# Two-layer trunk with RWKV, LRU and retention mixers and feed-forward blocks

A Trainium2 kernel in raw Bass, and a series of changes to it. Each change is traced through the code, then its result is given.

The kernel carries 512 tokens of 1024 features through four pairs of mixer channels (`PAIRS = 4`), a feed-forward block, a retention layer and a second feed-forward block. Weight chunks stream on the sync queue into a ring of three slots; ScalarE's `split_hi` rounds `raw` into `WH`, VectorE's `split_lo` puts the remainder into `WL`, in the bytes of `raw`, and TensorE forms each product as three matmuls into one of eight PSUM banks. GpSimd adds partial sums and loads the pair tables. Counting semaphores order everything: `raw_loaded0` to `raw_loaded2`, `w_hi` and `w_lo` pass a chunk forward, `chunk_left` lets the load of chunk c go out at c - 1, and `acc_full` and `acc_free` hand each bank between TensorE and VectorE.

## The inputs

The reference program's inputs, by name, type and shape:

~~~text
x: float32 [1, 512, 1024]
norm_mix_pre: float32 [2, 1024]
norm_mix_post: float32 [2, 1024]
norm_ffn_pre: float32 [2, 1024]
norm_ffn_post: float32 [2, 1024]
ffn_w_in: float32 [2, 1024, 4096]
ffn_w_out: float32 [2, 4096, 1024]
ab_w_in: float32 [1, 1024, 2816]
ab_w_out: float32 [1, 1024, 1024]
lru_conv_w: float32 [1, 4, 512]
lru_conv_b: float32 [1, 512]
lru_wa: float32 [1, 8, 64, 64]
lru_ba: float32 [1, 512]
lru_wx: float32 [1, 8, 64, 64]
lru_bx: float32 [1, 512]
lru_lambda: float32 [1, 512]
rwkv_mu: float32 [1, 1792]
rwkv_w0: float32 [1, 512]
rwkv_w2: float32 [1, 64, 512]
rwkv_a0: float32 [1, 512]
rwkv_a2: float32 [1, 64, 512]
rwkv_g2: float32 [1, 128, 512]
rwkv_k_k: float32 [1, 512]
rwkv_k_a: float32 [1, 512]
rwkv_r_k: float32 [1, 512]
rwkv_ln_w: float32 [1, 512]
rwkv_ln_b: float32 [1, 512]
ret_w_in: float32 [1, 1024, 6144]
ret_w_out: float32 [1, 2048, 1024]
~~~

## The kernel

This version passes the check below. Parts that the changes do not touch are left out, as marked.

~~~python
from contextlib import ExitStack
import numpy as np
import concourse.bass as bass
from concourse import mybir
F32 = mybir.dt.float32
F32R = mybir.dt.float32r
ALU = mybir.AluOpType
ACT = mybir.ActivationFunctionType
P = 128
D = 1024
T = 512
KT = D // P
TT = T // P
FF = 4 * D
EPS = 1e-6
C = 64
NCH = T // C
PAIRS = 4
LRU_C = 8.0
LN_EPS = 64e-5
EXP_HALF = float(np.exp(-0.5))
RET_HEADS = 4
RET_DV = 512
CHUNK = 2048
RING = 3
QUARTERS = 4
def in_chunk(pair):
    return 4 * pair if pair else 1
def out_chunk(pair):
    return 7 + 4 * pair if pair + 1 < PAIRS else 16
AG_CHUNKS = [in_chunk(pair) + 2 for pair in range(PAIRS)]
# ... lines 32 to 34 left out
ALL_CHUNKS = FFN1_CHUNK + 8 * QUARTERS
V_NORM = 0
V_MU_LORA = 2 * 4 * KT
V_LAM = V_MU_LORA + 2
V_MIX = V_LAM + PAIRS
V_ONE = V_MIX + 3 * PAIRS
NVEC = V_ONE + 1
# ... lines 42 to 44 left out
NPAIR = P_VEC + 14
K_EYE, K_EYE2, K_HEAD1, K_HEADS = 0, 128, 192, 194
K_D16T, K_D16, K_O, K_LT, K_LE = (322 + 64 * i for i in range(5))
K_RESET = 322 + 64 * 5
NCONST = K_RESET + T
R_COS, R_SIN, R_DECAY = 0, T, 2 * T
NRET = 2 * T + RET_HEADS * T
SERIES = {
# ... lines 53 to 70 left out
SERIES_OF = {name: (group, k, len(names.split())) for group, names in SERIES.items()
# ... lines 72 to 97 left out
    def __init__(self):
        self.n = [0] * 8
    def next(self, b):
        self.n[b] += 1
        return self.n[b]
    def now(self, b):
        return self.n[b]
def trunk_kernel(nc, x, weights, pairs, vectors, const, ret_const, out):
    with ExitStack() as ctx:
        def sb(name, cols, dt=F32):
            return ctx.enter_context(nc.sbuf_tensor(name, [P] + (cols if isinstance(cols, list) else [cols]), dt))
        sems = {}
        def S(name):
            name = SERIES_OF.get(name, (name,))[0]
            if name not in sems:
                sems[name] = ctx.enter_context(nc.semaphore(name))
            return sems[name]
        def nth(name, n):
            if name not in SERIES_OF:
                return S(name), n
            _, place, size = SERIES_OF[name]
            return S(name), (n - 1) * size + place + 1
        h = sb("h", [KT, T])
        f = sb("f", [KT, T])
        XH = sb("XH", [KT, T], F32R)
        XL = sb("XL", [KT, T], F32R)
# ... lines 124 to 138 left out
        ARENA = 88512
# ... lines 140 to 142 left out
            def __init__(self, at=start):
                self.at = at
            def __call__(self, name, cols, dt=F32):
                cols = cols if isinstance(cols, list) else [cols]
                t = nc.alloc_sbuf_tensor_at(name, [P] + cols, dt, offset=self.at)
                self.at += (int(np.prod(cols)) * 4 + 31) // 32 * 32
                assert self.at <= start + ARENA, (name, self.at - start)
                return t
# ... lines 151 to 153 left out
        NORM = norm.at
        ab = Place()
        W = [ab(f"W{i}", T) for i in range(12)]
# ... lines 157 to 166 left out
        AH, AL = ffn("AH", [KT, T], F32R), ffn("AL", [KT, T], F32R)
# ... lines 168 to 171 left out
        BH, BL = re("BH", [4, T], F32R), re("BL", [4, T], F32R)
# ... lines 173 to 176 left out
        bank = [ctx.enter_context(nc.psum_tensor(f"bank{i}", [P, T], F32)) for i in range(8)]
# ... lines 178 to 182 left out
        X = [(XH[:, kt, :], XL[:, kt, :]) for kt in range(KT)]
        A = [(AH[:, kt, :], AL[:, kt, :]) for kt in range(KT)]
        B = [(BH[:, k, :], BL[:, k, :]) for k in range(4)]
        def chunked(t):
            return t[:].rearrange("p (c t) -> p c t", t=C)
        def table(k):
            return cst[:, k:k + C][:, None, :].to_broadcast([P, NCH, C])
        def gain(layer, kind, kt):
            i = V_NORM + (layer * 4 + kind) * KT + kt
            return vec[:, i:i + 1]
        def pv(q, pair):
            return pp[pair % 2][:, q:q + 1]
        def size(c):
            return CHUNK // 2 if c in AG_CHUNKS else CHUNK
        def split_hi(act, c):
            if c < ALL_CHUNKS:
                i, n = c % RING, size(c)
                act.wait_ge(S(f"raw_loaded{i}"), c // RING * 16 + 16)
                nc.scalar.activation(WH[i][:, :n], raw[i][:, :n], ACT.Copy).then_inc(S("w_hi"), 1)
        def split_lo(dve, c):
            if c < ALL_CHUNKS:
                i, n = c % RING, size(c)
                dve.wait_ge(S("w_hi"), c + 1)
                nc.vector.tensor_tensor(WL[i][:, :n], raw[i][:, :n], WH[i][:, :n], ALU.subtract).then_inc(S("w_lo"), 1)
        def chunk_ready(pe, c):
            pe.wait_ge(S("w_lo"), c + 1)
        def wtile(c, row, col, width):
            o = row * width + col
            return WH[c % RING][:, o:o + P], WL[c % RING][:, o:o + P]
        def columns(c, j, rows=KT, width=2 * P):
            return [wtile(c, k, j * P, width) for k in range(rows)]
        def units(pe, use, banks, ws, xs, left=0, tile_ready=None, part=None):
            for b in banks if part is None or part[0] == 0 else ():
                n = use.next(b)
                if n > 1:
                    pe.wait_ge(S(f"acc_free{b}"), n - 1)
            for k, (xh, xl) in enumerate(xs):
                if part is not None and not part[0] <= k < part[1]:
                    continue
                if tile_ready:
                    tile_ready(k)
                for b, w in zip(banks, ws):
                    wh, wl = w[k]
                    first = k == 0 and b == banks[0]
                    mm = pe.matmul(bank[b][:], wh, xh, start=(k == 0), stop=False)
                    if first and left > 0:
                        mm.then_inc(S("chunk_left"), 1)
                    mm = pe.matmul(bank[b][:], wh, xl, start=False, stop=False)
                    if first and left > 1:
                        mm.then_inc(S("chunk_left"), 1)
                    mm = pe.matmul(bank[b][:], wl, xh, start=False, stop=(k == len(xs) - 1))
                    if k == len(xs) - 1:
                        mm.then_inc(S(f"acc_full{b}"), 1)
        def token_sums(pe, b, src, first, last):
            for t in range(TT):
                mm = pe.matmul(bank[b][:, t:t + 1], src[:, t * P:(t + 1) * P], ones1, start=(first and t == 0),
                               stop=(last and t == TT - 1), skip_group_check=True)
            return mm
        def spread(pe, b, src):
            for t in range(TT):
                mm = pe.transpose(bank[b][:, t * P:(t + 1) * P], src[:, t:t + 1].to_broadcast([P, P]), eye)
            return mm
        def pre_sums_pe(pe, m):
            pe.wait_ge(S("hsq_sum_a"), 3 * m + 3)
            token_sums(pe, 4, sum_a, True, False)
            pe.wait_ge(S("hsq_sum_b"), 3 * m + 3)
            token_sums(pe, 4, sum_b, False, True).then_inc(S("pre_sums"), 1)
        def pre_spread_pe(pe, m):
            pe.wait_ge(S("pre_rstd"), m + 1)
            spread(pe, 5, pre_rstd).then_inc(S("pre_spread"), 1)
        def post_norm_pe(pe, m):
            pe.wait_ge(S("fsq_sum_a"), 3 * m + 3)
            token_sums(pe, 4, sum_a, True, False)
            pe.wait_ge(S("fsq_sum_b"), 2 * m + 2)
            token_sums(pe, 4, sum_b, False, False)
            pe.wait_ge(S("fsq"), m * KT + KT)
            token_sums(pe, 4, sq[:, KT - 1, :], False, True).then_inc(S("post_sums"), 1)
            pe.wait_ge(S("post_rstd"), m + 1)
            spread(pe, 5, post_rstd).then_inc(S("post_spread"), 1)
        def x_tiles(pe, m):
            def tile_ready(kt):
                pe.wait_ge(S("x_hi"), m * KT + kt + 1)
                pe.wait_ge(S("x_lo"), m * KT + kt + 1)
            return tile_ready
        def square_f(act, m, kt, use, b):
            act.wait_ge(S(f"acc_free{b}"), use.next(b))
            nc.scalar.activation(sq[:, kt, :], f[:, kt, :], ACT.Square).then_inc(S("fsq"), 1)
        def post_root_act(act, m):
            act.wait_ge(S("post_sums"), m + 1)
            nc.scalar.activation(post_root, bank[4][:, 0:TT], ACT.Sqrt, bias=epsc[:, 0:1],
                                 scale=1.0 / D).then_inc(S("post_root"), 1)
        def h_is_ready(eng, m, kt):
            eng.wait_ge(S("h_odd" if kt % 2 else "h_even"), m * KT // 2 + kt // 2 + 1)
# ... lines 276 to 284 left out
        def pre_root_act(act, m):
            act.wait_ge(S("pre_sums"), m + 1)
            nc.scalar.activation(pre_root, bank[4][:, 0:TT], ACT.Sqrt, bias=epsc[:, 0:1],
                                 scale=1.0 / D).then_inc(S("pre_root"), 1)
        def pre_copy_act(act, m):
            act.wait_ge(S("pre_spread"), m + 1)
            nc.scalar.activation(rB[:], bank[5][:], ACT.Copy).then_inc(S("rb_ready"), 1)
        def x_low(dve, m, layer, kind, kt):
            dve.wait_ge(S("x_hi"), m * KT + kt + 1)
            nc.vector.scalar_tensor_tensor(XL[:, kt, :], h[:, kt, :], gain(layer, kind, kt), XH[:, kt, :],
                                           ALU.mult, ALU.subtract).then_inc(S("x_lo"), 1)
        def pre_sums_dve(dve, m):
            for i in range(3):
                dve.wait_ge(S("hsq"), m * KT + 2 * i + 3)
                if i:
                    dve.wait_ge(S("hsq_sum_a"), 3 * m + i)
                nc.vector.tensor_tensor(sum_a, sum_a if i else sq[:, 0, :], sq[:, 2 * i + 2, :],
                                        ALU.add).then_inc(S("hsq_sum_a"), 1)
        def pre_sums_pool(pool, m):
            for i in range(3):
                pool.wait_ge(S("hsq"), m * KT + 2 * i + 4)
                if i:
                    pool.wait_ge(S("hsq_sum_b"), 3 * m + i)
                nc.gpsimd.tensor_tensor(sum_b, sum_b if i else sq[:, 1, :], sq[:, 2 * i + 3, :],
                                        ALU.add).then_inc(S("hsq_sum_b"), 1)
        def pre_rstd_dve(dve, m):
            dve.wait_ge(S("pre_root"), m + 1)
            nc.vector.reciprocal(pre_rstd, pre_root).then_inc(S("pre_rstd"), 1)
        def post_sum_pool(pool, m):
            for i in range(3):
                pool.wait_ge(S("fsq"), m * KT + 2 * i + 3)
                if i:
                    pool.wait_ge(S("fsq_sum_a"), 3 * m + i)
                nc.gpsimd.tensor_tensor(sum_a, sum_a if i else sq[:, 0, :], sq[:, 2 * i + 2, :],
                                        ALU.add).then_inc(S("fsq_sum_a"), 1)
        def post_sum_dve(dve, m, i):
            dve.wait_ge(S("fsq"), m * KT + 2 * i + 4)
            if i:
                dve.wait_ge(S("fsq_sum_b"), 2 * m + i)
            nc.vector.tensor_tensor(sum_b, sum_b if i else sq[:, 1, :], sq[:, 2 * i + 3, :],
                                    ALU.add).then_inc(S("fsq_sum_b"), 1)
        def add_to_h(ops, kt):
            ops.tensor_tensor(h[:, kt, :], h[:, kt, :], hn[:, kt % 2, :],
                              ALU.add).then_inc(S("h_odd" if kt % 2 else "h_even"), 1)
        def residual_dve(dve, m, post, pre=None):
# ... lines 330 to 332 left out
            for kt in range(KT + 1):
# ... lines 334 to 341 left out
                if kt and pre:
                    x_low(dve, m + 1, *pre, kt - 1)
        def residual_pool(pool, m):
            for kt in range(1, KT, 2):
                pool.wait_ge(S("post_term"), m * KT + kt + 1)
                add_to_h(nc.gpsimd, kt)
        def add_to_f(dve, use, b, m, first):
            n = use.next(b)
            dve.wait_ge(S(f"acc_full{b}"), n)
            if first:
                nc.vector.tensor_copy(f[:, m, :], bank[b][:]).then_inc(S(f"acc_free{b}"), 1)
            else:
                nc.vector.tensor_tensor(f[:, m, :], f[:, m, :], bank[b][:], ALU.add).then_inc(S(f"acc_free{b}"), 1)
# ... lines 355 to 358 left out
                def a_tile(kt):
                    pe.wait_ge(S("a_lo"), done + kt + 1)
# ... lines 361 to 395 left out
        def ffn_dve(dve, use, c0, m, layer):
            dve.wait_ge(S("rb_ready"), m + 1)
            for q in range(QUARTERS):
                done = 8 * QUARTERS * layer + 8 * q
                for j in range(16):
# ... lines 401 to 415 left out
                    else:
                        add_to_f(dve, use, b, j - 8, q == 0)
                        if q == QUARTERS - 1 and j in (12, 14):
                            post_sum_dve(dve, m, j // 2 - 6)
                    if j % 2 == 0 and (q or j):
                        split_lo(dve, c0 + 8 * q + j // 2 + 2)
        UNITS = {"k": (0, 1), "r": (0, 0), "v": (1, 0), "ax": (1, 1), "ag": (2, 0)}
        ROWS = (slice(0, C), slice(C, P))
        def in_bank(name, pair):
            if pair == 0 and name in ("k", "r"):
                return 2 if name == "k" else 3
            return 1 if name in ("r", "ax") else 0
        def in_unit(pe, use, name, pair, part=(0, KT)):
            k, half = UNITS[name]
            c = in_chunk(pair) + k
            new = name in ("k", "v", "ag")
            if new and part[0] == 0:
                chunk_ready(pe, c)
            units(pe, use, [in_bank(name, pair)], [columns(c, half, KT, P if name == "ag" else 2 * P)], X,
                  1 if new and (name != "k" or pair == 0) else 0, part=part)
        def in_evac(dve, use, name, pair):
            b = in_bank(name, pair)
            n = use.next(b)
            dve.wait_ge(S(f"acc_full{b}"), n)
            if pair:
                dve.wait_ge(*nth({"r": "r_mixed", "k": "k_mixed", "v": "v_mixed", "ax": "lru_in",
                                  "ag": "ya_ready"}[name], pair))
            dst = {"r": Ur[:, 1:], "k": Uk[:, 1:], "v": Uv[:, 1:], "ax": Uax[:, 3:], "ag": Uag[:]}[name]
            nc.vector.tensor_tensor(dst, bank[b][:], rB[:], ALU.mult).then_inc(S(f"acc_free{b}"), 1)
            dve.wait_ge(S(f"acc_free{b}"), n)
        def by_chunk(pe, b, lhsT, rhs, signal, left=0):
            for c in range(NCH):
                cols = slice(c * C, (c + 1) * C)
                for rows in ROWS:
                    mm = pe.matmul(bank[b][rows, cols], lhsT[rows, cols], rhs[rows, :] if rhs is eye2 else rhs[rows, cols],
                                   start=True, stop=True)
                    if left and c == 0 and rows is ROWS[0]:
                        mm.then_inc(S("chunk_left"), 1)
            mm.then_inc(S(signal), 1)
        def head_sums(pe, b, src, signal):
            for t in range(TT):
                mm = pe.matmul(bank[b][:, 2 * t:2 * t + 2], src[:, t * P:(t + 1) * P], head1,
                               start=(t == 0), stop=(t == TT - 1), skip_group_check=True)
            mm.then_inc(S(signal), 1)
        def head_spread(pe, b, src, signal):
            for t in range(TT):
                for j, rows in enumerate(ROWS):
                    mm = pe.matmul(bank[b][rows, t * P:(t + 1) * P],
                                   src[:, 2 * t + j:2 * t + j + 1].to_broadcast([P, C]), eye,
                                   start=True, stop=True)
            mm.then_inc(S(signal), 1)
        def out_bank(m, pair):
            return m % 4 if pair == PAIRS - 1 else (m + 1) % 2
        def y_tile(pe, pair):
            def ready(k):
                pe.wait_ge(S("yb_lo" if k else "ya_lo"), pair + 1)
            return ready
        def out_units(pe, use, pair):
            c = out_chunk(pair)
            chunk_ready(pe, c)
            y = pair % 2
            ws = [[wtile(c, k, m * P, D) for k in range(2)] for m in range(KT)]
            ys = [(yH[y][:, k, :], yL[y][:, k, :]) for k in range(2)]
            if pair == PAIRS - 1:
                units(pe, use, range(4), ws[:4], ys, 0, y_tile(pe, pair))
            for m in range(4 if pair == PAIRS - 1 else 0, KT):
                units(pe, use, [out_bank(m, pair)], [ws[m]], ys, 1 if m == 0 else 0, y_tile(pe, pair) if m == 0 else None)
        def front_pe(pe, use, p):
            def need(*names):
                for name in names:
                    pe.wait_ge(*nth(name, p + 1))
            def was(*names):
                for name in names:
                    pe.wait_ge(*nth(name, p))
            def low_ranks():
                w = pp[p % 2]
                pe.wait_ge(S(f"pp_loaded{p % 2}"), 16 * (p // 2) + 16)
                pe.matmul(bank[3][:], w[0:C, P_W2A2:P_W2A2 + P], lora[0:C, :], start=True, stop=True).then_inc(S("lin_w"), 1)
                pe.matmul(bank[4][:], w[C:P, P_W2A2:P_W2A2 + P], lora[C:P, :], start=True, stop=True).then_inc(S("lin_a"), 1)
            if p == 0:
                in_unit(pe, use, "k", 0)
                pe.wait_ge(S("const_loaded"), 16)
                pre_spread_pe(pe, 0)
                in_unit(pe, use, "r", 0)
                in_unit(pe, use, "v", 0)
                pe.wait_ge(S("lora_ready"), 2)
                pe.wait_ge(S("acc_free2"), use.now(2))
                pe.wait_ge(S("acc_free3"), use.now(3))
                low_ranks()
                need("kk_sq")
                head_sums(pe, 6, W[7], "kk_sum")
                in_unit(pe, use, "ax", 0)
                need("kk_inv")
                head_spread(pe, 5, kkinv, "kk_spread")
            else:
                if p < PAIRS:
                    low_ranks()
                was("ys")
                pe.matmul(bank[5][:], heads, Zt[:], start=True, stop=True).then_inc(S("y_sum"), 1)
                if p < PAIRS:
                    in_unit(pe, use, "k", p, (0, 3))
                was("yc_sq")
                head_sums(pe, 6, ARK, "y_var")
                if p < PAIRS:
                    in_unit(pe, use, "k", p, (3, KT))
                was("ln_inv")
                head_spread(pe, 7, lninv, "ln_spread")
                if p < PAIRS:
                    in_unit(pe, use, "r", p, (0, 4))
                    need("kk_sq")
                    head_sums(pe, 6, W[7], "kk_sum")
                    in_unit(pe, use, "r", p, (4, KT))
                    need("kk_inv")
                    was("yc")
                    head_spread(pe, 5, kkinv, "kk_spread")
                    in_unit(pe, use, "v", p)
            if p < PAIRS:
                need("rk_ready")
                if p:
                    was("yn")
                pe.matmul(bank[7][:], heads, W[3][:], start=True, stop=True).then_inc(S("rk_sum"), 1)
                pe.matmul(bank[2][:], pp[p % 2][:, P_G2:P_G2 + P], gate_in[:], start=True, stop=True).then_inc(S("lin_g"), 1)
                if p:
                    in_unit(pe, use, "ax", p)
                in_unit(pe, use, "ag", p)
                need("lru_in", "decay_rate", "iclr")
                pe.wait_ge(S("gate_blocks"), 4 * p + 4)
                pe.matmul(bank[3][:], BDa[:], lax[:], start=True, stop=True).then_inc(S("gate_r"), 1)
                pe.matmul(bank[4][:], BDx[:], lax[:], start=True, stop=True).then_inc(S("gate_i"), 1)
            if p:
                out_units(pe, use, p - 1)
        def chunks_pe(pe, use, p):
            def need(*names):
                for name in names:
                    pe.wait_ge(*nth(name, p + 1))
            need("z_ready", "b_ready", "kk_spread")
            by_chunk(pe, 5, W[6], W[5], "azb_t", 1)
            by_chunk(pe, 6, W[5], W[6], "azb")
            need("bonus")
            by_chunk(pe, 7, W[5], eye2, "z_turned")
            need("g_out")
            by_chunk(pe, 2, W[2], eye2, "v_turned")
            need("nt", "nn", "lru_r", "lru_i")
            by_chunk(pe, 3, W[0], W[1], "m2")
            by_chunk(pe, 4, W[1], W[0], "m2_t")
            need("z_by_token")
            by_chunk(pe, 7, W[7], W[5], "azk_t")
            need("v_by_token")
            by_chunk(pe, 2, W[7], Rd, "ark_t")
            need("m2_s", "m2_ts")
            by_chunk(pe, 3, W[10], W[9], "m4")
            by_chunk(pe, 4, W[9], W[10], "m4_t")
            need("e1", "o")
            by_chunk(pe, 6, W[9], W[4], "e2")
            need("azk", "v_by_token")
            by_chunk(pe, 5, W[8], Vt, "x2")
            need("m4_s", "e2_s", "ark")
            by_chunk(pe, 2, W[11], W[5], "e4")
            need("m4_ts")
            by_chunk(pe, 3, W[3], W[11], "m8")
            by_chunk(pe, 7, W[7], eye2, "k_turned")
            need("m8_s", "e4_s")
# ... lines 578 to 624 left out
        def front_act(act, use, p):
            def need(*names):
                for name in names:
                    act.wait_ge(*nth(name, p + 1))
            def was(*names):
                for name in names:
                    act.wait_ge(*nth(name, p))
            def evac(name, dst, b, ready, func=ACT.Copy, **kw):
                need(name)
                nc.scalar.activation(dst[:], bank[b][:], func, **kw).then_inc(S(ready), 1)
            if p:
                was("y_heads")
                nc.scalar.activation(Zt[:], bank[2][:], ACT.Copy).then_inc(S("ys"), 1)
            if p < PAIRS:
                act.wait_ge(S(f"pp_loaded{p % 2}"), 16 * (p // 2) + 16)
                evac("lin_w", W[3], 3, "decay_rate", ACT.Sigmoid, bias=pv(Q_W0, p))
                evac("lin_a", W[4], 4, "iclr", ACT.Sigmoid, bias=pv(Q_A0, p))
# ... lines 642 to 662 left out
            if p < PAIRS:
# ... lines 664 to 676 left out
                nc.scalar.activation(Uag[:], Uag[:], ACT.Gelu_apprx_tanh).then_inc(S("gelu"), 1)
                split_hi(act, 4 * p + 5)
                need("ya_ready")
                nc.scalar.activation(yH[p % 2][:, 0, :], Bt[:], ACT.Copy).then_inc(S("ya_hi"), 1)
        def chunks_act(act, use, p):
            def need(*names):
                for name in names:
                    act.wait_ge(*nth(name, p + 1))
            def evac(name, dst, b, ready):
                need(name)
                nc.scalar.activation(dst[:], bank[b][:], ACT.Copy).then_inc(S(ready), 1)
            evac("z_turned", Zt, 7, "z_by_token")
            evac("v_turned", Vt, 2, "v_by_token")
            evac("m2", W[9], 3, "m2_s")
            evac("m4", W[11], 3, "m4_s")
            evac("x2", X2, 5, "x2_s")
            evac("m8", W[8], 3, "m8_s")
            need("ya_lo")
            evac("k_turned", Kt, 7, "k_by_token")
            evac("b_turned", Bt, 5, "b_by_token")
            evac("po", W[1], 2, "po_s")
            evac("yz", W[10], 3, "yz_s")
            evac("yx", W[11], 7, "yx_s")
            evac("w1", W[7], 3, "w1_s")
            if p == PAIRS - 1:
                split_hi(act, FFN0_CHUNK + 1)
        MIXES = {"k": (Uk, W[1], 1), "r": (Ur, W[0], 0), "v": (Uv, W[2], 2)}
        def shift_mix(dve, p, name):
            U, dst, k = MIXES[name]
            mu = V_MIX + k * PAIRS + p
            nc.vector.tensor_tensor(mixdiff[:], U[:, 0:T], U[:, 1:T + 1], ALU.subtract).then_inc(S(name + "_diff"), 1)
            dve.wait_ge(S(name + "_diff"), p + 1)
            nc.vector.scalar_tensor_tensor(dst[:], mixdiff[:], vec[:, mu:mu + 1], U[:, 1:T + 1], ALU.mult,
                                           ALU.add).then_inc(S(name + "_mixed"), 1)
        def front_dve(dve, use, p):
            def need(*names):
                for name in names:
                    dve.wait_ge(*nth(name, p + 1))
            def was(*names):
                for name in names:
                    dve.wait_ge(*nth(name, p))
            def conv():
                nc.vector.tensor_scalar(lax[:], Uax[:, 0:T], pv(Q_CW, p), pv(Q_CB, p), ALU.mult, ALU.add).then_inc(S("conv"), 1)
                for k in range(1, 4):
                    dve.wait_ge(S("conv"), 3 * p + k)
                    nc.vector.scalar_tensor_tensor(lax[:], Uax[:, k:k + T], pv(Q_CW + k, p), lax[:], ALU.mult,
                                                   ALU.add).then_inc(S("lru_in" if k == 3 else "conv"), 1)
            def normalized():
                was("ln_spread", "yc")
                nc.vector.tensor_tensor(O[:], Vt[:], bank[7][:], ALU.mult).then_inc(S("yn"), 1)
                was("yn")
                nc.vector.tensor_scalar(O[:], O[:], pv(Q_LNW, p - 1), pv(Q_LNB, p - 1), ALU.mult,
                                        ALU.add).then_inc(S("y_affine"), 1)
                was("y_affine", "bonus")
                nc.vector.tensor_tensor(O[:], O[:], bonus[:], ALU.add).then_inc(S("y_bonus"), 1)
                was("y_bonus", "g_out")
                nc.vector.tensor_tensor(Zt[:], O[:], gout[:], ALU.mult).then_inc(S("yb_ready"), 1)
            def yb_low():
                was("yb_ready", "yb_hi")
                nc.vector.tensor_tensor(yL[(p - 1) % 2][:, 1, :], Zt[:], yH[(p - 1) % 2][:, 1, :],
                                        ALU.subtract).then_inc(S("yb_lo"), 1)
            def head_centred():
                was("ys", "y_sum")
                nc.vector.scalar_tensor_tensor(Vt[:], bank[5][:], -1.0 / C, Zt[:], ALU.mult,
                                               ALU.add).then_inc(S("yc"), 1)
            def head_inverse():
                was("ln_root")
                nc.vector.reciprocal(lninv[:], lnroot[:]).then_inc(S("ln_inv"), 1)
            if p == PAIRS:
                head_centred()
                head_inverse()
                normalized()
                yb_low()
                split_lo(dve, FFN0_CHUNK + 1)
                return
            if p:
                head_centred()
            else:
                for name in "krv":
                    in_evac(dve, use, name, p)
                    shift_mix(dve, p, name)
            need("decay_rate")
            nc.vector.tensor_tensor_scan(W[5][:], cst[:, K_RESET:K_RESET + T], W[3][:], 0.0, ALU.mult,
                                         ALU.add).then_inc(S("cumlog"), 1)
            need("cumlog")
            nc.vector.tensor_tensor(W[6][:], W[5][:], W[3][:], ALU.subtract).then_inc(S("cumlog_before"), 1)
# ... lines 763 to 792 left out
                                           ALU.mult).then_inc(S("z_ready"), 1)
            nc.vector.tensor_tensor(mixdiff[:], W[11][:], W[4][:], ALU.mult).then_inc(S("b_plain"), 1)
            need("b_plain")
            nc.vector.tensor_tensor(W[6][:], mixdiff[:], W[9][:], ALU.mult).then_inc(S("b_ready"), 1)
            if p:
                yb_low()
                in_evac(dve, use, "v", p)
                need("b_ready")
                shift_mix(dve, p, "v")
            need("rk_sum", "v_mixed")
            nc.vector.tensor_tensor(bonus[:], W[2][:], bank[7][:], ALU.mult).then_inc(S("bonus"), 1)
            split_lo(dve, 4 * p + 3)
            dve.wait_ge(S("blocks_zero"), 2)
            if p:
                was("gate_i")
            for dst, k in ((BDa, P_WA), (BDx, P_WX)):
                for j, rows in enumerate(ROWS):
                    nc.vector.tensor_copy(dst[rows, j * C:(j + 1) * C],
                                          pp[p % 2][rows, k:k + C]).then_inc(S("gate_blocks"), 1)
            in_evac(dve, use, "ax", p)
            conv()
            in_evac(dve, use, "ag", p)
            need("lru_i", "lru_in")
            nc.vector.tensor_tensor(Bt[:], Bt[:], lax[:], ALU.mult).then_inc(S("lru_iu"), 1)
            if p:
                for m in range(4):
                    add_to_f(dve, use, out_bank(m, p - 1), m, p == 1)
            need("lru_a", "lru_root")
            nc.vector.scalar_tensor_tensor(Kt[:], ARB[:], 1.0, Kt[:], ALU.add, ALU.mult).then_inc(S("lru_scale"), 1)
            need("lru_scale", "lru_iu")
            nc.vector.tensor_tensor(Kt[:], Kt[:], Bt[:], ALU.mult).then_inc(S("lru_drive"), 1)
            split_lo(dve, 4 * p + 4)
            if p:
                for m in range(4, 6):
# ... lines 827 to 836 left out
        def chunks_dve(dve, use, p):
            def need(*names):
                for name in names:
                    dve.wait_ge(*nth(name, p + 1))
            def add(dst, a, b, name, ready):
                need(name)
                nc.vector.tensor_tensor(dst[:], a[:], bank[b][:], ALU.add).then_inc(S(ready), 1)
            def masked(dst, b, k, name, ready):
                need(name)
                nc.vector.tensor_tensor(chunked(dst), chunked(bank[b]), table(k), ALU.mult).then_inc(S(ready), 1)
            def copied(dst, b, name, ready):
                need(name)
                nc.vector.tensor_copy(dst[:], bank[b][:]).then_inc(S(ready), 1)
            masked(W[0], 5, K_D16T, "azb_t", "nt")
            masked(W[1], 6, K_D16, "azb", "nn")
# ... lines 852 to 874 left out
            for c in range(NCH - 1):
                cols = slice(c * C, (c + 1) * C)
                dve.wait_ge(S("state_full"), (NCH - 1) * p + c + 1)
                nc.vector.tensor_scalar(W[3][:, cols], bank[3 + c % 2][:, cols], PC[:, c:c + 1], None,
                                        ALU.mult).then_inc(S("state"), 1)
            split_lo(dve, 4 * p + 5)
        def chunks_pool(pool, p):
            pool.wait_ge(*nth("nt", p + 1))
            nc.gpsimd.tensor_tensor(chunked(W[4]), chunked(W[0]), table(K_EYE2), ALU.add).then_inc(S("e1"), 1)
            pool.wait_ge(*nth("e2_s", p + 1))
            pool.wait_ge(*nth("po_ts", p + 1))
            nc.gpsimd.tensor_tensor(chunked(W[4]), chunked(W[9]), table(K_EYE2), ALU.add).then_inc(S("ipt"), 1)
        def front_pool(pool, p):
            if p and p + 1 < PAIRS:
                pool.wait_ge(*nth("y_affine", p))
                pool.dma_start(pp[(p + 1) % 2][:], pairs[p + 1]).then_inc(S(f"pp_loaded{(p + 1) % 2}"), 16)
        def mixers_ab(eng, use, front, chunks):
            for p in range(PAIRS):
                front(eng, use, p)
                chunks(eng, use, p)
            front(eng, use, PAIRS)
        def last_out_pe(pe, use):
            post_norm_pe(pe, 0)
        def last_out_act(act, use):
            for m in range(KT):
                square_f(act, 0, m, use, out_bank(m, PAIRS - 1))
            post_root_act(act, 0)
        def last_out_dve(dve, use):
            for m in range(KT):
                add_to_f(dve, use, out_bank(m, PAIRS - 1), m, False)
                if m in (4, 6):
                    post_sum_dve(dve, 0, m // 2 - 2)
        def ab_uses(use):
            for j in range(2):
                use.next(j)
            for p in range(PAIRS):
                for name in UNITS:
                    use.next(in_bank(name, p))
                for m in range(KT if p else 0):
                    use.next(out_bank(m, p - 1))
        RET_OUT = [2, 3, 0, 1, 0, 1, 0, 1]
        def ret_pe(pe, use, m):
            for hd in range(RET_HEADS):
                n4 = 4 * hd
                c = RET_CHUNK0 + 8 * hd
                qk = [columns(c, 0), columns(c, 1), columns(c + 1, 0), columns(c + 1, 1)]
                if hd == 0:
                    chunk_ready(pe, c + 1)
                    ready = x_tiles(pe, m)
                    units(pe, use, [0, 1, 6, 7], qk, X, 1, ready, (0, 6))
                    pre_sums_pe(pe, m)
                    units(pe, use, [0, 1, 6, 7], qk, X, 0, ready, (6, 7))
                    pre_spread_pe(pe, m)
                    units(pe, use, [0, 1, 6, 7], qk, X, 0, ready, (7, 8))
                    pe.wait_ge(S("rb_ready"), m + 1)
                else:
# ... lines 931 to 937 left out
                for half in range(2):
                    cv = c + 2 + half
                    chunk_ready(pe, cv)
                    for k in range(4):
                        kt = half * 4 + k
                        wh, wl = (w[cv % RING][:, k * T:(k + 1) * T] for w in (WH, WL))
                        for t in range(TT):
                            tok = slice(t * P, (t + 1) * P)
                            mm = pe.matmul(bank[2 + t][:], XH[:, kt, tok], wh, start=(kt == 0), stop=False)
                            if k == 0 and t == 0:
                                mm.then_inc(S("chunk_left"), 1)
                            mm = pe.matmul(bank[2 + t][:], XH[:, kt, tok], wl, start=False, stop=False)
                            if k == 0 and t == 0 and half == 0 and hd == 0:
                                mm.then_inc(S("chunk_left"), 1)
                            mm = pe.matmul(bank[2 + t][:], XL[:, kt, tok], wh, start=False, stop=(kt == KT - 1))
                mm.then_inc(S("v_full"), 1)
                def gate(E, part=None):
                    cg = c + 4 + E // 2
                    if E % 2 == 0:
                        chunk_ready(pe, cg)
                    units(pe, use, [E % 2], [columns(cg, E % 2)], X, 1 if E % 2 == 0 else 0, part=part)
# ... lines 959 to 984 left out
                def b_tile(k):
                    pe.wait_ge(S("y_lo"), n4 + k + 1)
# ... lines 987 to 1009 left out
                def gate(E):
                    act.wait_ge(S(f"acc_free{E % 2}"), use.next(E % 2))
                    nc.scalar.activation(sg[:, E, :], sg[:, E, :], ACT.Silu).then_inc(S("silu"), 1)
# ... lines 1013 to 1038 left out
        def ret_dve(dve, use, m):
# ... lines 1040 to 1045 left out
            for hd in range(RET_HEADS):
# ... lines 1047 to 1050 left out
                for k, dst in ((0, qr), (1, kr)):
# ... lines 1052 to 1063 left out
                    dve.wait_ge(S(f"acc_free{b}"), n0)
                    nc.vector.tensor_tensor(dst[:, 0, :], rt[:, 0, :], rt[:, 1, :], ALU.subtract).then_inc(S("qk_rotated"), 1)
                    nc.vector.tensor_tensor(dst[:, 1, :], rt[:, 2, :], rt[:, 3, :], ALU.add).then_inc(S("qk_rotated"), 1)
                    split_lo(dve, c + 3 + k)
                split_lo(dve, c + 5)
# ... lines 1069 to 1073 left out
                def gate_out(E):
                    n = gates_out[E] = use.next(E % 2)
                    dve.wait_ge(S(f"acc_full{E % 2}"), n)
                    nc.vector.tensor_tensor(sg[:, E, :], bank[E % 2][:], rB[:],
                                            ALU.mult).then_inc(S(f"acc_free{E % 2}"), 1)
# ... lines 1079 to 1086 left out
                def gated(E):
                    dve.wait_ge(S("ysq_ready"), n4 + E + 1)
                    dve.wait_ge(S("silu"), n4 + E + 1)
                    nc.vector.tensor_tensor(yv[:, E, :], bank[2 + E][:], sg[:, E, :], ALU.mult).then_inc(S("y_gated"), 1)
# ... lines 1091 to 1117 left out
        def _(sync):
# ... lines 1119 to 1125 left out
            for c in range(1, ALL_CHUNKS):
                if c >= RING:
                    sync.wait_ge(S("chunk_left"), c - RING + 2)
                sync.dma_start(raw[c % RING][:, :size(c)], weights[c][:, :size(c)]).then_inc(S(f"raw_loaded{c % RING}"), 16)
            for kt in range(KT):
# ... lines 1131 to 1133 left out
        @block.gpsimd
        def _(pool):
            nc.gpsimd.memset(epsc[:, 0:1], EPS).then_inc(S("eps"), 1)
            nc.gpsimd.memset(epsc[:, 1:2], LN_EPS).then_inc(S("eps"), 1)
            for U, w in ((Ur, 1), (Uk, 1), (Uv, 1), (Uax, 3)):
                nc.gpsimd.memset(U[:, 0:w], 0.0).then_inc(S("edge_zero"), 1)
            nc.gpsimd.memset(BDa[:], 0.0).then_inc(S("blocks_zero"), 1)
            nc.gpsimd.memset(BDx[:], 0.0).then_inc(S("blocks_zero"), 1)
            for p in range(2):
                pool.dma_start(pp[p][:], pairs[p]).then_inc(S(f"pp_loaded{p}"), 16)
            pre_sums_pool(pool, 0)
            for p in range(PAIRS):
                front_pool(pool, p)
                chunks_pool(pool, p)
            for m in range(4):
# ... lines 1149 to 1152 left out
                if m == 0:
                    pool.dma_start(rc[:], ret_const).then_inc(S("rc_loaded"), 16)
                if m == 1:
                    for hd in range(RET_HEADS):
                        pool.wait_ge(S("ysq_ready"), 4 * hd + 2)
                        nc.gpsimd.tensor_tensor(sum_a, ysq[:, 0, :], ysq[:, 1, :], ALU.add).then_inc(S("ysq_summed"), 1)
                        pool.wait_ge(S("ysq_ready"), 4 * hd + 3)
                        pool.wait_ge(S("ysq_summed"), 2 * hd + 1)
                        nc.gpsimd.tensor_tensor(sum_a, sum_a, ysq[:, 0, :], ALU.add).then_inc(S("ysq_summed"), 1)
        @block.tensor
        def _(pe):
# ... lines 1164 to 1205 left out
        def _(dve):
            use = Count()
            V = nc.vector
# ... lines 1209 to 1222 left out
            def step(ins):
                ins.then_inc(S("sp_step"), 1)
                steps[0] += 1
                dve.wait_ge(S("sp_step"), steps[0])
# ... lines 1227 to 1257 left out
            for m, c0, layer, kind, post, pre in ((1, FFN0_CHUNK, 0, 2, (0, 3), (1, 0)), (2, RET_CHUNK0, 1, 0, (1, 1), (1, 2)),
# ... lines 1259 to 1266 left out
                residual_dve(dve, m, post, pre)
def tile_rows(w, rows, cols):
    part = w[rows, cols]
    k = part.shape[0] // P
    return part.reshape(k, P, part.shape[1]).transpose(1, 0, 2).reshape(P, -1)
# ... lines 1272 to 1277 left out
    def pair_in(p):
        col = {"ax": p * P, "ag": W2 + p * P, "r": 2 * W2 + p * P, "k": 3 * W2 + p * P, "v": 4 * W2 + p * P}
        for one, two in (("r", "k"), ("v", "ax")):
            both = np.concatenate([ab_in[:, s(col[one], P)], ab_in[:, s(col[two], P)]], axis=1)
            chunks.append(tile_rows(both, every, every))
        ag = tile_rows(ab_in, every, s(col["ag"], P))
        chunks.append(np.concatenate([ag, ag], axis=1))
    def pair_out(p):
        rows = np.concatenate([ab_out[s(p * P, P)], ab_out[s(W2 + p * P, P)]], axis=0)
        chunks.append(tile_rows(rows, every, every))
# ... lines 1288 to 1292 left out
    def mlp(layer):
        w1, w2 = a["ffn_w_in"][layer], a["ffn_w_out"][layer]
        for q in range(QUARTERS):
            for j in range(4):
                chunks.append(tile_rows(w1, every, s(q * D + j * 2 * P, 2 * P)))
            for j in range(4):
                chunks.append(tile_rows(w2, s(q * D, D), s(j * 2 * P, 2 * P)))
# ... lines 1300 to 1324 left out
def vector_table(a):
    norms = np.stack([a[k] for k in ("norm_mix_pre", "norm_mix_post", "norm_ffn_pre", "norm_ffn_post")], axis=1)
    norms = norms.reshape(2 * 4 * KT, P).T
    mu = a["rwkv_mu"][0][3 * D // 2:].reshape(2, P).T
    lam = a["lru_lambda"][0].reshape(PAIRS, P).T
    mix = a["rwkv_mu"][0][:3 * D // 2].reshape(3 * PAIRS, P).T
    return np.concatenate([norms, mu, lam, mix, lam[:, 0:1]], axis=1)
def kernel(**inputs):
# ... lines 1333 to 1345 left out
    args = [nc.dram_tensor(k, v.shape, F32, kind="ExternalInput").ap() for k, v in arrays.items()]
    out = nc.dram_tensor("out_fm", (D, T), F32, kind="ExternalOutput").ap()
# ... lines 1348 to 1351 left out
~~~

## The check

Each version is built for the chip and then run in the instruction-level simulator with its race detector on. The run must end, and the outputs must be finite and agree with the reference within bounds. A version can fail by a data race (a PSUM bank conflict among them), a semaphore race, a deadlock, NaN or inf, wrong values, a read of memory that it has not written, or a refusal by the build. The simulator fills memory that was never written with NaN and refuses most reads of bytes that still belong to an earlier tile.

## Change 1, to the kernel above

~~~diff
--- before.py
+++ after.py
@@ -432,7 +432,7 @@
             if new and part[0] == 0:
                 chunk_ready(pe, c)
             units(pe, use, [in_bank(name, pair)], [columns(c, half, KT, P if name == "ag" else 2 * P)], X,
-                  1 if new and (name != "k" or pair == 0) else 0, part=part)
+                  1 if new else 0, part=part)
         def in_evac(dve, use, name, pair):
             b = in_bank(name, pair)
             n = use.next(b)
@@ -449,8 +449,6 @@
                 for rows in ROWS:
                     mm = pe.matmul(bank[b][rows, cols], lhsT[rows, cols], rhs[rows, :] if rhs is eye2 else rhs[rows, cols],
                                    start=True, stop=True)
-                    if left and c == 0 and rows is ROWS[0]:
-                        mm.then_inc(S("chunk_left"), 1)
             mm.then_inc(S(signal), 1)
         def head_sums(pe, b, src, signal):
             for t in range(TT):
@@ -477,7 +475,7 @@
             ws = [[wtile(c, k, m * P, D) for k in range(2)] for m in range(KT)]
             ys = [(yH[y][:, k, :], yL[y][:, k, :]) for k in range(2)]
             if pair == PAIRS - 1:
-                units(pe, use, range(4), ws[:4], ys, 0, y_tile(pe, pair))
+                units(pe, use, range(4), ws[:4], ys, 1, y_tile(pe, pair))
             for m in range(4 if pair == PAIRS - 1 else 0, KT):
                 units(pe, use, [out_bank(m, pair)], [ws[m]], ys, 1 if m == 0 else 0, y_tile(pe, pair) if m == 0 else None)
         def front_pe(pe, use, p):
@@ -549,7 +547,7 @@
                 for name in names:
                     pe.wait_ge(*nth(name, p + 1))
             need("z_ready", "b_ready", "kk_spread")
-            by_chunk(pe, 5, W[6], W[5], "azb_t", 1)
+            by_chunk(pe, 5, W[6], W[5], "azb_t")
             by_chunk(pe, 6, W[5], W[6], "azb")
             need("bonus")
             by_chunk(pe, 7, W[5], eye2, "z_turned")
@@ -698,8 +696,6 @@
             evac("yz", W[10], 3, "yz_s")
             evac("yx", W[11], 7, "yx_s")
             evac("w1", W[7], 3, "w1_s")
-            if p == PAIRS - 1:
-                split_hi(act, FFN0_CHUNK + 1)
         MIXES = {"k": (Uk, W[1], 1), "r": (Ur, W[0], 0), "v": (Uv, W[2], 2)}
         def shift_mix(dve, p, name):
             U, dst, k = MIXES[name]
@@ -747,7 +743,6 @@
                 head_inverse()
                 normalized()
                 yb_low()
-                split_lo(dve, FFN0_CHUNK + 1)
                 return
             if p:
                 head_centred()
@@ -898,12 +893,16 @@
         def last_out_act(act, use):
             for m in range(KT):
                 square_f(act, 0, m, use, out_bank(m, PAIRS - 1))
+                if m == 4:
+                    split_hi(act, FFN0_CHUNK + 1)
             post_root_act(act, 0)
         def last_out_dve(dve, use):
             for m in range(KT):
                 add_to_f(dve, use, out_bank(m, PAIRS - 1), m, False)
                 if m in (4, 6):
                     post_sum_dve(dve, 0, m // 2 - 2)
+                if m == 5:
+                    split_lo(dve, FFN0_CHUNK + 1)
         def ab_uses(use):
             for j in range(2):
                 use.next(j)
~~~

The change moves `chunk_left` increments from `by_chunk` to the k units of later pairs and the last `out_units`, and moves both splits of `FFN0_CHUNK + 1` into `last_out_act` and `last_out_dve`. Two things are to be checked: whether every `raw_loaded` wait in `split_hi` is reachable with the later increments, and whether the moved splits keep `w_hi` and `w_lo` counting chunks in order.

Only the counts 5, 9, 13 and 17 of `chunk_left` move, from the `azb_t` matmuls to the k units of pairs 1 to 3 and the last `out_units`. The load of chunk c waits for c - 1, so only chunks 6, 10, 14 and 18 load later. Pair p's k unit waits for `was("ys")`, the first instruction of `front_act(p)`, and for chunk 4p, split one pair earlier. `front_act(p - 1)` splits chunk 4p + 1 and `chunks_act` splits none, so `split_hi` of 4p + 2 stands behind ys. Chunk 18 needs the first matmul of the last `out_units`; its `split_hi` follows the fifth `square_f`, which needs a later unit's result. Every wait is reachable.

ScalarE splits chunk 17 as `4 * p + 5` at p == 3, then 18 in `last_out_act`. VectorE ends `chunks_dve(3)` with 17, `front_dve(4)` returns without a split, and 18 follows `add_to_f` at m == 5. Its `w_hi` wait needs `square_f` at m == 4, already freed by VectorE. Both counts go from 18 to 19 in order.

Verdict: it passes the check.

Result: the version passed the check.

## Change 2, to the kernel above

~~~diff
--- before.py
+++ after.py
@@ -432,7 +432,7 @@
             if new and part[0] == 0:
                 chunk_ready(pe, c)
             units(pe, use, [in_bank(name, pair)], [columns(c, half, KT, P if name == "ag" else 2 * P)], X,
-                  1 if new and (name != "k" or pair == 0) else 0, part=part)
+                  1 if new else 0, part=part)
         def in_evac(dve, use, name, pair):
             b = in_bank(name, pair)
             n = use.next(b)
~~~

The change makes the k unit of every pair, rather than only pair 0's, increment `chunk_left` at its first matmul, while `by_chunk` and `out_units` stay as they are. Two things are to be checked: whether each chunk transition adds exactly one to `chunk_left`, and whether a slot of `raw`, `WH` and `WL` is refilled only after the last read of the chunk it held.

Through `chunks_pe(3)` the kernel above prints 16 increments of `chunk_left`: three in pair 0's units, nine in v, ag and output units, four in `by_chunk`. `split_hi(act, FFN0_CHUNK + 1)`, for chunk 18, stands in `chunks_act(3)` and needs 17, so one increment precedes pair 0. Pair 0 then gives 2, 3 and 4, and `by_chunk(pe, 5, W[6], W[5], "azb_t", 1)` gives 5 for leaving chunk 3. The k unit of pair 1 now adds 6 at its first matmul. The step from chunk 3 to chunk 4 is counted twice.

Chunk 7 goes into `raw[1]` after `chunk_left` reaches 7 - 3 + 2 = 6. Slot 1 holds chunk 4. At 6 only the first product of tile k == 0 is done; the third matmul of that tile still reads `WL[1]`, as do seven more tiles and the whole r unit. No other wait ties this load to TensorE. The refill of slot 1 races with the reads of `WL[1]`.

Verdict: it fails with a data race.

Result: the version failed with a data race.

~~~text
RaceCondition: Single-core race (core 0)
WRITE(raw1_52) without proper synchronization with prior op READ(WL1_53) which is PE instruction #738, but this WRITE is only synchronized with PE instructions through #736. The current op is SDMA packets on HWDGE queue of SP (qSPDynamicHW) engines 0,1,2,3,4,5,6,7,8,9,10,11,12,13,14,15 (#13 on engine 0).
Prior Instruction I-1351 :  PE Matmult out=[dt.float32@bank0_set:[[512, 128], [1, 512]]] in=[dt.float32r@XH_set:[[4096, 128], [1, 512]], dt.float32r@WL1_53_set+128:[[2048, 128], [1, 128]]] start_tensor_calc=False stop_tensor_calc=False tile_size=(128, 128) tile_position=(0, 0) 
[cut]
~~~

## Change 3, to the kernel above

~~~diff
--- before.py
+++ after.py
@@ -898,6 +898,8 @@
         def last_out_act(act, use):
             for m in range(KT):
                 square_f(act, 0, m, use, out_bank(m, PAIRS - 1))
+                if m == 4:
+                    split_hi(act, FFN0_CHUNK + 1)
             post_root_act(act, 0)
         def last_out_dve(dve, use):
             for m in range(KT):
~~~

The change adds a `split_hi` call for `FFN0_CHUNK + 1` after the fifth `square_f` in `last_out_act`, leaving the call in `chunks_act` in place. Two things are to be checked: whether `w_hi` reaching `c + 1` still means that chunk `c` is in `WH` at every later `split_lo`, and whether the added read of `raw` and write of `WH` are ordered against that slot's other accesses.

`chunks_act` still calls `split_hi(act, FFN0_CHUNK + 1)` at p == 3, right after chunk 17 (`4 * p + 5`), so this is chunk 18 and brings `w_hi` to 19. The added call finds `raw_loaded0` already at 18 // 3 * 16 + 16 = 112 and brings `w_hi` to 20 with no split of chunk 19. The wait for `c + 1` no longer means that chunk c is in `WH`.

Chunk 18 is in slot 0. `split_lo(dve, FFN0_CHUNK + 1)` ends `front_dve(4)`, ahead of the `add_to_f` whose `acc_free0` the fifth `square_f` awaits, so `WL[0]` is already written. `h`, `f`, `XH`, `XL` take 64 KiB a partition and `ARENA` 86; three separate 24 KiB rings would make 222, above the 208 usable by the Trainium skill's SBUF page. `split_lo` reads `raw` with `WH`, and matmuls need `WH` with `WL`, so `raw` and `WL` share bytes. The added read of `raw[0]` hits bytes that now belong to `WL[0]`. The surplus count comes only when this instruction completes, so the read is met first.

Verdict: it reads memory that it has not written, or goes out of bounds.

Result: the version read memory that it had not written, or went out of bounds.

~~~text
RuntimeError: Attempt to read data for sbuf tensor raw0_49 (id: 11) accessed memory that's potentially conflicting with
  - WL0_50 (line 130, 
~~~
